# A change to a kernel

A Trainium2 kernel in Tile for eight cores. Each change is traced through the code before it is run; then its result is given, and at the end why.

## The inputs

From the reference program:

~~~python
D_MODEL = 2048
BATCH = 1
SEQ = 256
DEPTH = 2
HEAD_DIM = 128
BLOCK = 128
A_HEADS = D_MODEL // (2 * HEAD_DIM)
DILATED_GROUPS = ((128, 1), (512, 4), (2048, 16))
B_HEADS = D_MODEL // (2 * HEAD_DIM)
MLA_Q_LORA = 512
MLA_KV_LORA = 256
MLA_NOPE = 128
MLA_ROPE = 64
MLA_V = 128
C_HEADS = D_MODEL // HEAD_DIM
PEER_HEADS = 8
PEER_N_KEYS = 128
PEER_N_EXPERTS = PEER_N_KEYS * PEER_N_KEYS
PEER_TOPK = 16
PEER_QUERY_DIM = 256
PEER_HALF = PEER_QUERY_DIM // 2
PEER_CHUNK = 128
ROPE_THETA = 10000.0
LN_EPS = 1e-5
RMS_EPS = 1e-6
NEG_INF = -1e30
DN_ALPHA = (2 * DEPTH) ** 0.25
DN_BETA = (8 * DEPTH) ** -0.25
N_EVEN = (DEPTH + 1) // 2
N_ODD = DEPTH // 2
A_QKV = 3 * A_HEADS * HEAD_DIM
EVEN_IN = A_QKV + MLA_Q_LORA + MLA_KV_LORA + MLA_ROPE
EVEN_MIX = A_HEADS * HEAD_DIM + B_HEADS * MLA_V
ODD_IN = 3 * C_HEADS * HEAD_DIM
ODD_MIX = C_HEADS * HEAD_DIM
kernel_name = "hybrid_dilated_mla_stickbreak_peer_deepnorm"
_drawn_inputs = setup_float32
def setup_float32(seed: int = 0) -> dict:
    key = jax.random.key(0)
    ks = jax.random.split(key, 16)
    f32 = jnp.float32
    def nrm(k, shape, scale):
        return jax.random.normal(k, shape, f32) * scale
    return {
        "x": nrm(ks[0], (BATCH, SEQ, D_MODEL), 1.0),
        "a_w_in": nrm(ks[1], (N_EVEN, D_MODEL, EVEN_IN), D_MODEL ** -0.5),
        "b_q_norm": 1.0 + nrm(ks[2], (N_EVEN, MLA_Q_LORA), 0.01),
        "b_w_q_b": nrm(ks[3], (N_EVEN, MLA_Q_LORA, B_HEADS * (MLA_NOPE + MLA_ROPE)), MLA_Q_LORA ** -0.5),
        "b_kv_norm": 1.0 + nrm(ks[4], (N_EVEN, MLA_KV_LORA), 0.01),
        "b_w_kv_b": nrm(ks[5], (N_EVEN, MLA_KV_LORA, B_HEADS * (MLA_NOPE + MLA_V)), MLA_KV_LORA ** -0.5),
        "ab_w_out": nrm(ks[6], (N_EVEN, EVEN_MIX, D_MODEL), DN_BETA * EVEN_MIX ** -0.5),
        "c_w_in": nrm(ks[7], (N_ODD, D_MODEL, ODD_IN), D_MODEL ** -0.5),
        "c_w_out": nrm(ks[8], (N_ODD, ODD_MIX, D_MODEL), DN_BETA * ODD_MIX ** -0.5),
        "peer_w_query": nrm(ks[9], (DEPTH, D_MODEL, PEER_HEADS * PEER_QUERY_DIM), D_MODEL ** -0.5),
        "peer_sub_keys": nrm(ks[10], (DEPTH, PEER_HEADS, 2, PEER_N_KEYS, PEER_HALF), PEER_HALF ** -0.5),
        "peer_u": nrm(ks[11], (DEPTH, PEER_N_EXPERTS, D_MODEL), D_MODEL ** -0.5),
        "peer_v": nrm(ks[12], (DEPTH, PEER_N_EXPERTS, D_MODEL), DN_BETA),
        "ln_gain": 1.0 + nrm(ks[13], (DEPTH, 2, D_MODEL), 0.01),
        "ln_bias": nrm(ks[14], (DEPTH, 2, D_MODEL), 0.01),
    }
def setup_float32(seed=0):
    import zlib
    import numpy as np
    out = dict(_drawn_inputs(seed))
    spreads = {}
    factors = {'b_q_norm': 5.438, 'b_kv_norm': 4.971}
    for name, (base, spread) in spreads.items():
        noise = np.random.default_rng([zlib.crc32(name.encode()), seed]).standard_normal(out[name].shape)
        drawn = base * np.exp(spread * noise) if base else spread * noise
        out[name] = __import__('jax').numpy.asarray(drawn.astype(out[name].dtype))
    for name, factor in factors.items():
        out[name] = (out[name] * factor).astype(out[name].dtype)
    return out
def setup_inputs():
    return {k: jnp.asarray(v).astype(jnp.bfloat16) for k, v in setup_float32(0).items()}
~~~

## The kernel

This version passes the check below. Parts that the changes do not touch are left out, as marked.

~~~python
import math
from contextlib import ExitStack
import numpy as np
import ml_dtypes
import concourse.bass as bass
from concourse import mybir
BF = mybir.dt.bfloat16
HF = mybir.dt.float16
F32 = mybir.dt.float32
U32 = mybir.dt.uint32
AF = mybir.ActivationFunctionType
OP = mybir.AluOpType
AX = mybir.AxisListType
ALPHA = 4.0 ** 0.25
LN_EPS = 1e-5
RMS_EPS = 1e-6
NEG = -1e30
GROUPS = [list(range(8))]
CORES = ("core_a", "core_b", "hbm")
def input_shard_spec():
    return {
        "b_w_q_b": (None, None, CORES),
        "b_w_kv_b": (None, None, CORES),
        "c_w_out": (None, CORES, None),
        "peer_w_query": (None, None, CORES),
        "peer_sub_keys": (None, CORES, None, None, None),
        "peer_u": (None, CORES, None),
        "peer_v": (None, CORES, None),
    }
def _constants():
    t = np.arange(256)
    def tables(half):
        inv = 10000.0 ** (-np.arange(half, dtype=np.float64) / half)
        ang = (t[:, None].astype(np.float32) * inv[None, :].astype(np.float32)).astype(np.float64)
        return np.cos(ang), np.sin(ang)
    def by_chunk(a):
        return a.reshape(2, 128, -1).transpose(1, 0, 2).reshape(128, -1)
    ca, sa = tables(64)
    cm, sm = tables(32)
# ... lines 40 to 58 left out
LP=[None]
class Weave:
    COLUMN = 0.0665 / 128
    def __init__(self):
        self.now = self.dma = self.end = self.due = 0.0
        self.free = dict.fromkeys(("pe", "dve", "act", "pool"), 0.0)
        self.flags, self.chains = {}, []
        self.writes, self.reads, self.before, self.rings = {}, {}, {}, {}
        self.table = None
    def add(self, gen, prio):
        self.chains.append([prio, 0.0, None, gen])
        self.chains.sort(key=lambda c: c[0])
    def mark(self, name):
        print("MARK %-10s now %.1f -> %.1f" % (name, self.now+8.7, max(self.end,self.due)+8.7))
        self.flags[name] = max(self.end, self.due)
    def mark_at(self, name, t):
        self.flags[name] = t
    def load(self, name, cost):
        self.dma = max(self.dma, self.now + 1.3) + cost
        self.flags[name] = self.dma + 1.9
    @staticmethod
    def _span(ap):
        width = 4 if ap.dtype in (F32, U32) else 2
        lo = ap.offset
        hi = lo + sum(d[0] * (d[1] - 1) for d in list(ap.ap)[1:]) + 1
        return ap.tensor.name, lo * width, hi * width
    def _latest(self, table, ap, eng):
        name, lo, hi = self._span(ap)
        return max((t + (0.13 if e == eng else 0.17) for a, b, t, e in table.get(name, ()) if a < hi and lo < b), default=0.0)
    def _note(self, table, ap, t, eng):
        name, lo, hi = self._span(ap)
        table.setdefault(name, []).append((lo, hi, t, eng))
        del table[name][:-48]
    def slot(self, tag, name, bufs):
        ring = self.rings.setdefault(tag, [])
        ring.append(name)
        if len(ring) > bufs:
            self.before[name] = ring.pop(0)
    def last_use(self, name):
        return max((t for tab in (self.writes, self.reads) for _, _, t, _ in tab.get(name, ())), default=0.0)
    def room(self, tag, bufs):
        ring = self.rings.get(tag, ())
        return self.last_use(ring[0]) + 0.1 if len(ring) >= bufs else 0.0
    def issue(self, eng, op, args, kw):
# ... lines 103 to 136 left out
        self.end = max(self.end, t)
    def sent(self, name, dst, src):
        t = max(self.free["pool"], self._latest(self.writes, src, "pool"))
        self.free["pool"] = t + 0.06
        size = math.prod(dst.shape) * (4 if dst.dtype == F32 else 2)
        self.dma = max(self.dma, t + 0.35) + 1.46 * size / 524288
        self.flags["s_" + name] = t
        self.flags[name] = self.dma + 1.8
        print("MARK SENT_%-10s now %.1f sent %.1f dma %.1f -> %.1f" % (name, self.now+8.7, t+8.7, self.dma+8.7, self.flags[name]+8.7))
        self._note(self.writes, dst, self.dma + 1.8, "dma")
    def _due(self, c):
        t = c[1]
        for n in c[2] or ():
            if isinstance(n, float):
                t = max(t, n)
                continue
            if n not in self.flags:
                return None
            t = max(t, self.flags[n])
        return t
    def run(self):
        while self.chains:
            due = [(self._due(c), c) for c in self.chains]
            ready = [(t, c) for t, c in due if t is not None and t <= self.now]
            if not ready:
                ts = [t for t, c in due if t is not None]
                assert ts, [c[2] for c in self.chains]
                self.now = min(ts)
                continue
            self.due, c = ready[0]
            self.end = 0.0
            try:
                r = next(c[3])
            except StopIteration:
                self.chains.remove(c)
                continue
            self.now = max(self.now, self.free["pe"])
            print("PECE", LP[0], "%.2f" % (self.free["pe"] + 8.7), "0", c[0], c[3].__name__)
            if isinstance(r, tuple):
                c[1], c[2] = max(self.due, self.end), r
                continue
            t = max(self.due, self.end) if r.get("wait", True) else self.now
            c[1], c[2] = t + r.get("lat", 0.0), None
class Timed:
    def __init__(self, engine, weave, key):
        self.engine, self.weave, self.key = engine, weave, key
    def __getattr__(self, op):
        f = getattr(self.engine, op)
        def call(*args, **kw):
            r = f(*args, **kw)
            self.weave.issue(self.key, op, args, kw)
            return r
        return call
class Banks:
    def __init__(self, pool, weave, bufs):
        self.pool, self.weave, self.bufs = pool, weave, bufs
    def tile(self, shape, dtype, name, tag):
        t = self.pool.tile(shape, dtype, name=name, tag=tag)
        self.weave.slot(tag, t.tensor.name, self.bufs)
        return t
def kernel(tc, ins, outs):
    nc = tc.nc
    out = outs[0]
    pid = nc.sync.partition_id()
    const = _constants()
    id_d = nc.inline_tensor(const["id"], name="own_id")
# ... lines 203 to 205 left out
    CH = range(2)
    M = 0.0665
    U = dict
    W = Weave()
    T, V, S, G = (Timed(e, W, k) for e, k in ((nc.tensor, "pe"), (nc.vector, "dve"), (nc.scalar, "act"), (nc.gpsimd, "pool")))
    dep = mybir.DependencyInfo(mybir.DependencyClass.Sync, mybir.DependencyReason.DATA)
    with ExitStack() as es:
        cp = es.enter_context(tc.sbuf_pool(name="cp", bufs=1))
        xp = es.enter_context(tc.sbuf_pool(name="xp", bufs=1))
        utp = es.enter_context(tc.sbuf_pool(name="utp", bufs=16))
        stp = es.enter_context(tc.sbuf_pool(name="stp", bufs=10))
        usp = es.enter_context(tc.sbuf_pool(name="usp", bufs=3))
        bigp = es.enter_context(tc.sbuf_pool(name="bigp", bufs=4))
        pp = es.enter_context(tc.sbuf_pool(name="pp", bufs=1))
        lp = es.enter_context(tc.sbuf_pool(name="lp", bufs=1))
        w0_cm = tc.sbuf_pool(name="w0", bufs=1)
        w0 = w0_cm.__enter__()
        wp = None
        ps_t = Banks(es.enter_context(tc.psum_pool(name="ps_t", bufs=3)), W, 3)
        ps_m = Banks(es.enter_context(tc.psum_pool(name="ps_m", bufs=3)), W, 3)
        ps_s = Banks(es.enter_context(tc.psum_pool(name="ps_s", bufs=2)), W, 2)
        x_f = [xp.tile([128, 1024], F32, name=f"x_f{c}") for c in CH]
        ff = [xp.tile([128, 8, 256], HF, name=f"ff{c}") for c in CH]
        pr = [xp.tile([16, 8, 48], HF, name=f"pr{c}") for c in CH]
        gr = [xp.tile([128, 8, 256], HF, name=f"gr{c}") for c in CH]
        lat_f = [x_f[c][:, 0:832] for c in CH]
        x_all = [x_f[c][:].bitcast(HF).rearrange("p (r k t) -> p k r t", r=8, t=16) for c in CH]
        es.enter_context(tc.manual_schedule())
        last_pe = [None]
        def mm(o_, l_, r_, first, last):
            last_pe[0] = T.matmul(o_, l_, r_, start=first, stop=last)
            LP[0] = last_pe[0].ins.name
            return last_pe[0]
        def mmx(o_, l_, c, k, first, last):
            mm(o_.rearrange("p (r t) -> p r t", t=16), l_, x_all[c][:, k], first, last)
        a_w = ins["a_w_in"]
        idb_t = cp.tile([128, 128], BF, name="idb_t")
        nc.sync.dma_start(out=idb_t[:], in_=id_d[:, :])
        idb = idb_t[:]
        x_nat = []
        def load_x(c):
            t_ = bigp.tile([128, 2048], BF, name="x_nat", tag="big")
            nc.sync.dma_start(out=t_[:], in_=ins["x"][0, c * 128 : (c + 1) * 128, :])
            x_nat.append(t_)
        load_x(0)
        w_lat = utp.tile([128, 16, 104], BF, name="w_lat", tag="ut")
        nc.sync.dma_start(
            out=w_lat[:],
            in_=a_w[0, :, bass.ds(pid * 104 + 3072, 104)].rearrange("(k p) n -> p k n", p=128),
        )
        load_x(1)
        w_a = []
        def load_wa(s, after=None):
            t_ = utp.tile([128, 16, 128], BF, name="w_a", tag="ut")
            d = nc.sync.dma_start(
                out=t_[:],
                in_=a_w[0, :, bass.ds(pid * 128 + 1024 * s, 128)].rearrange("(k p) n -> p k n", p=128),
            )
            w_a.append(t_)
            if after is not None:
                tc.add_manual_dep(d.ins, after.ins.name, dep, reason="the latents go first")
            W.load(f"wa{s}", 2.9)
# ... lines 268 to 270 left out
        W.dma = 7.1
        cl, cd, ct = (cp.tile([128, const[n].shape[1]], F32, name="c_" + n) for n in ("lat", "dil", "late"))
        gains = w0.tile([6, 128], BF, name="gains")
        nc.gpsimd.dma_start(out=gains[0:4, :], in_=ins["b_q_norm"][0].rearrange("(c p) -> c p", p=128))
        nc.gpsimd.dma_start(out=gains[4:6, :], in_=ins["b_kv_norm"][0].rearrange("(c p) -> c p", p=128))
        ln_raw = w0.tile([128, 128], BF, name="ln_raw")
        nc.gpsimd.dma_start(out=ln_raw[0:64, :], in_=ins["ln_gain"].rearrange("l s (k p) -> (l s k) p", p=128))
        nc.gpsimd.dma_start(out=ln_raw[64:128, :], in_=ins["ln_bias"].rearrange("l s (k p) -> (l s k) p", p=128))
        wq_raw = w0.tile([128, 4, 192], BF, name="wq_raw")
        wkv_raw = w0.tile([128, 2, 256], BF, name="wkv_raw")
        x_own = usp.tile([128, 2048], BF, name="x_own", tag="uraw")
        cos_m, sin_m = (cl[:, i * 64 : i * 64 + 64].rearrange("p (c i) -> p c i", c=2) for i in range(2))
        idf_t = cp.tile([128, 128], F32, name="idf_t")
        idh_t = cp.tile([128, 128], HF, name="idh_t")
        idf, idh = idf_t[:], idh_t[:]
        V.tensor_copy(out=idf, in_=idb)
        V.tensor_copy(out=idh, in_=idb)
        mask_b = cl[:, 128:384].bitcast(BF).rearrange("p (c k) -> p c k", c=2)
        cos_a, sin_a = (cd[:, i * 128 : i * 128 + 128].rearrange("p (c i) -> p c i", c=2) for i in range(2))
        mask_a = cd[:, 256:768].rearrange("p (c k) -> p c k", c=2)
        tri = ct[:, 0:128]
        ones_t = cp.tile([128, 128], F32, name="ones_t")
        inv_t = cp.tile([128, 128], F32, name="inv_t")
# ... lines 294 to 296 left out
        iota4 = ct[:, 128:384].bitcast(HF).rearrange("p (n f) -> p n f", f=4)
        mask_c = ct[:, 384:640].bitcast(BF).rearrange("p (c k) -> p c k", c=2)
        half = cp.tile([128, 16], F32, name="half")
        V.memset(half[:], -0.5)
        pm_inv = cp.tile([128, 2], F32, name="pm_inv")
        V.memset(pm_inv[:, 0:1], 1.0 / 2048)
        V.memset(pm_inv[:, 1:2], -1.0 / 2048)
        euler = cp.tile([128, 16], F32, name="euler")
        V.memset(euler[:], math.e)
        cat = [pp.tile([128, 2, 128], HF, name=f"cat{c}") for c in CH]
        gT = cp.tile([128, 6], F32, name="gT")
        lnp = cp.tile([128, 2, 2, 2, 16], F32, name="lnp")
        lat = [w0.tile([128, 104], F32, name=f"lat{c}") for c in CH]
        wqb = utp.tile([128, 4, 192], F32, name="wqb", tag="ut")
        wkvb = utp.tile([128, 2, 256], F32, name="wkvb", tag="ut")
        qkT = w0.tile([128, 2, 256], HF, name="qkT")
        va = w0.tile([128, 2, 128], HF, name="va")
        rs = w0.tile([128, 2, 4], F32, name="rs")
        vb = w0.tile([128, 2, 128], HF, name="vb")
        mT = w0.tile([128, 2, 256], F32, name="mT")
        mR = w0.tile([64, 2, 256], F32, name="mR")
        slots = iter(range(99))
        all_recv = [b[c][:] for c in CH for b in (x_f, ff, pr, gr)]
        cc = es.enter_context(tc.collective(replica_groups=GROUPS, shared_outs=all_recv, sems=27))
        def send(to, dst, src, **pattern):
            W.sent(to, dst, src)
            sem = cc.sems[next(slots)]
            n = cc.remote_dma_broadcast_einops(dst, src, remote_sem=sem, **pattern)
            cc.wait_inc(sem, n, acquire=[dst])
        warm = cp.tile([128, 128], BF, name="warm")
        V.memset(warm[:], 0.0)
        xT = [None, None]
        xn = [None, None]
        hold = {}
        def start():
            for c in CH:
                yield (f"x{c}",)
                xT[c] = bigp.tile([128, 16, 128], BF, name="xT", tag="big")
                for g in range(2):
                    tp = ps_t.tile([128, 8, 128], BF, name="tp", tag="tp")
                    for i in range(8):
                        k = g * 8 + i
                        T.transpose(tp[:, i, :], x_nat[c][:, k * 128 : (k + 1) * 128], idb)
                    eng = V.tensor_copy if g == 0 else S.copy
                    eng(out=xT[c][:, g * 8 : g * 8 + 8, :], in_=tp[:])
                yield U()
                yield ("wlat",)
                pl = ps_m.tile([128, 104], F32, name="pl", tag="mm")
                for k in range(16):
                    mm(pl[:], xT[c][:, k, :], w_lat[:, k, :], k == 0, k == 15)
                hold[c] = V.tensor_copy(out=lat[c][:], in_=pl[:])
                send(f"lat{c}", lat_f[c].rearrange("p (r f) -> p r f", r=8), lat[c][:], repeat="R p f -> S p R f")
                W.mark(f"xT{c}")
                W.mark(f"held{c}")
                yield U()
            yield ("sm0",)
            tpp = ps_t.tile([128, 256], BF, name="tpp", tag="tp")
# ... lines 354 to 357 left out
            for c in range(4):
                if c < 2:
                    V.tensor_scalar(wqb[:, c, :], wq_raw[:, c, :], gT[:, c : c + 1], None, OP.mult)
                else:
                    S.activation(wqb[:, c, :], wq_raw[:, c, :], AF.Copy, scale=gT[:, c : c + 1])
# ... lines 363 to 366 left out
        def own_x():
            yield ("xo",)
            tpo = ps_t.tile([128, 16, 32], BF, name="tpo", tag="tp")
            for k in range(16):
                T.transpose(tpo[:, k, :], x_own[0:32, k * 128 : (k + 1) * 128], idb[0:32, 0:32])
            for c in CH:
                xn[c] = pp.tile([128, 16, 16], F32, name="xn", tag="xn", bufs=4)
                V.tensor_copy(out=xn[c][:], in_=tpo[:, :, c * 16 : c * 16 + 16])
            W.mark("xn")
            yield U()
        def softmax_av(c, z, mask, scale, v_b, dst, z_pe):
            w = 128 * (c + 1)
            s_ = w0.tile([128, 256], F32, name="s_", tag="s_", bufs=2)
            V.scalar_tensor_tensor(s_[:, :w], z, scale, mask[:, c, :w], OP.mult, OP.add)
            st = w0.tile([128, 4], F32, name="st", tag="sst", bufs=4)
            V.tensor_reduce(st[:, 1:2], s_[:, :w], axis=AX.X, op=OP.max, negate=True)
            S.activation(s_[:, :w], s_[:, :w], AF.Exp, bias=st[:, 1:2], scale=1.0, accum_out=st[:, 2:3])
            yield U()
            V.reciprocal(st[:, 3:4], st[:, 2:3])
            pb = w0.tile([128, 256], HF, name="pb", tag="pb", bufs=2)
            V.tensor_scalar(pb[:, :w], s_[:, :w], st[:, 3:4], None, OP.mult)
            yield U()
            tp_ = ps_t.tile([128, 2, 128], HF, name="tpa", tag="tp")
            pT = w0.tile([128, 2, 128], HF, name="pT", tag="pT", bufs=2)
            for kt in range(c + 1):
                T.transpose(tp_[:, kt, :], pb[:, kt * 128 : (kt + 1) * 128], idh)
            V.tensor_copy(out=pT[:, : c + 1], in_=tp_[:, : c + 1])
            yield U()
            po = ps_s.tile([128, 128], F32, name="po", tag="sm")
            for kt in range(c + 1):
                mm(po[:], v_b[:, kt, :], pT[:, kt, :], kt == 0, kt == c)
            S.copy(out=dst, in_=po[:])
            yield U()
        def dilated(c):
            pq = ps_m.tile([128, 2, 128], F32, name="pq", tag="mm")
            qk = w0.tile([128, 2, 2, 64], HF, name="qk", tag="qk", bufs=2)
            for s in range(3):
                yield (f"xT{c}", f"wa{s}") + (("dil0",) if c else ())
                if s == 2:
                    pq = ps_m.tile([128, 1, 128], F32, name="pqv", tag="mm")
# ... lines 407 to 415 left out
                yield ("rope",) + (("A0",) if c else ())
                by_half = lambda t: t.rearrange("p s (h i) -> p (s h) i", h=2)
                cb_ = cos_a[:, c, None, :].to_broadcast([128, 4, 64])
                sb_ = sin_a[:, c, None, :].to_broadcast([128, 4, 64])
                ra = w0.tile([128, 2, 2, 64], F32, name="ra", tag="ra")
                rb = w0.tile([128, 2, 2, 64], F32, name="rb", tag="rb")
                V.tensor_tensor(ra[:].rearrange("p s h i -> p (s h) i"), by_half(pq[:]), cb_, OP.mult)
                V.tensor_tensor(rb[:].rearrange("p s h i -> p (s h) i"), by_half(pq[:]), sb_, OP.mult)
                V.tensor_tensor(qk[:, :, 0, :], ra[:, :, 0, :], rb[:, :, 1, :], OP.subtract)
                V.tensor_tensor(qk[:, :, 1, :], rb[:, :, 0, :], ra[:, :, 1, :], OP.add)
# ... lines 426 to 429 left out
            tq = ps_t.tile([128, 2, 128], HF, name="tq", tag="tp")
            for s in range(2):
                T.transpose(tq[:, s, :], qk[:, s].rearrange("p h i -> p (h i)"), idh)
            S.copy(out=qkT[:, :, c * 128 : (c + 1) * 128], in_=tq[:])
            yield U()
            z = ps_s.tile([128, 256], F32, name="z", tag="sm")
# ... lines 436 to 439 left out
        def latent(c):
            yield (f"lat{c}", "wqb", "cl") + (("mla0",) if c else ())
            latv = lat_f[c]
            latT = bigp.tile([128, 6, 128], F32, name="latT", tag="big")
            for g in range(2):
                tl = ps_m.tile([128, 3, 128], F32, name="tl", tag="mm")
# ... lines 446 to 449 left out
            junk = w0.tile([128, 512], F32, name="junk", tag="junk")
# ... lines 451 to 458 left out
            pq = ps_m.tile([128, 192], F32, name="pq2", tag="mm")
            for i in range(4):
                mm(pq[:], latT[:, i, :], wqb[:, i, :], i == 0, i == 3)
            qk_ = w0.tile([128, 2, 192], F32, name="qk_", tag="qk_", bufs=2)
            S.activation(qk_[:, 0, 0:128], pq[:, 0:128], AF.Copy, scale=rs[:, c, 0:1])
            rr = w0.tile([128, 2, 64], F32, name="rr", tag="rr", bufs=2)
# ... lines 465 to 468 left out
            ra = w0.tile([128, 2, 2, 32], F32, name="rma", tag="rma")
            rb = w0.tile([128, 2, 2, 32], F32, name="rmb", tag="rmb")
            rr4, ra4, rb4 = rr[:].rearrange("p s (h i) -> p (s h) i", h=2), *(a[:].rearrange("p s h i -> p (s h) i") for a in (ra, rb))
            V.tensor_tensor(ra4, rr4, cb_, OP.mult)
            V.tensor_tensor(rb4, rr4, sb_, OP.mult)
            V.tensor_tensor(qk_[:, :, 128:160], ra[:, :, 0, :], rb[:, :, 1, :], OP.subtract)
            V.tensor_tensor(qk_[:, :, 160:192], rb[:, :, 0, :], ra[:, :, 1, :], OP.add)
            yield U(wait=False)
            pk = ps_m.tile([128, 256], F32, name="pk2", tag="mm")
# ... lines 478 to 483 left out
            tn = ps_m.tile([128, 2, 128], F32, name="tn", tag="mm")
            tr = ps_s.tile([128, 2, 128], F32, name="tr", tag="sm")
            for s in range(2):
                T.transpose(tn[:, s, :], qk_[:, s, 0:128], idf)
                T.transpose(tr[0:64, s, :], qk_[:, s, 128:192], idf)
            V.tensor_copy(out=mT[:, :, c * 128 : (c + 1) * 128], in_=tn[:])
            S.copy(out=mR[:, :, c * 128 : (c + 1) * 128], in_=tr[0:64])
            yield U()
            z = ps_s.tile([128, 256], F32, name="z", tag="sm")
# ... lines 493 to 499 left out
        def paced(name, cost, tile_, src):
            if free[0]:
                nc.sync.dma_start(out=tile_, in_=src)
                W.load(name, cost)
                return
            yield (W.dma - 1.7,)
            d = nc.sync.dma_start(out=tile_, in_=src)
            tc.add_manual_dep(d.ins, last_pe[0].ins.name, dep, reason="paced loads")
            W.load(name, cost)
        def load_cols(name, src, store, pool=None, tag="st"):
            v = src.rearrange("(k p) n -> p k n", p=128)
            tiles = []
            for h in range(2):
                tiles.append((pool or stp).tile([128, 8, 256], BF, name="w" + name[0], tag=tag))
                yield from paced(name if h else name + "h", 1.59, tiles[h][:], v[:, h * 8 : h * 8 + 8, :])
            store[name] = lambda k, a=0, b=256: tiles[k // 8][:, k % 8, a:b]
        def load_wo(l):
            wo[l] = []
            for i in range(2):
                wo[l].append(stp.tile([128, 2048], BF, name="w_o", tag="st"))
                src = ins["ab_w_out"][0, bass.ds(pid * 128 + 1024 * i, 128), :] if l == 0 else ins["c_w_out"][0, i * 128 : (i + 1) * 128, :]
                yield from paced(f"wo{l}" if i else f"wo{l}h", 1.59, wo[l][i][:], src)
        def load_wq(l):
            yield from load_cols(f"q{l}", ins["peer_w_query"][l], wgt)
            skT[l] = lp.tile([128, 2, 128], BF, name="skr", tag="skr", bufs=2)
            yield from paced(f"wq{l}", 0.4, skT[l][:], ins["peer_sub_keys"][l, 0].rearrange("s n k -> n s k"))
        raws = {}
        bias_row, spread, eight = [], [], []
        def load_u(l, e):
            pool, tag = (utp, "ut") if e < 4 or l and 7 <= e < 11 else (stp, "st") if 7 <= e < 11 else (usp, "uraw")
            raws[l, e] = pool.tile([128, 2048], BF, name="uraw", tag=tag)
            yield from paced(f"u{l}_{e}", 1.59, raws[l, e][:], ins["peer_u"][l, e * 128 : (e + 1) * 128, :])
        def load_v(l, j8):
            src = ins["peer_v"][l, :, j8 * 256 : (j8 + 1) * 256]
            yield from load_cols(f"v{l}_{j8}", src, wgt, *(() if j8 < 4 else (utp, "ut")))
        def load_wc(s_):
            yield from load_cols(f"c{s_}", ins["c_w_in"][0, :, bass.ds(pid * 256 + 2048 * s_, 256)], wgt)
        def loads():
            nc.sync.dma_start(out=cl[:], in_=lat_d[:, :])
            W.load("cl", 0.6)
            nc.sync.dma_start(out=wq_raw[:], in_=ins["b_w_q_b"][0].rearrange("(c p) n -> p c n", p=128))
            nc.sync.dma_start(out=wkv_raw[:], in_=ins["b_w_kv_b"][0].rearrange("(c p) n -> p c n", p=128))
            W.load("sm0", 1.5)
            yield ("held0",)
            load_wa(0, hold[0])
            yield ("held1",)
            load_wa(1, hold[1])
            nc.sync.dma_start(out=cd[:, 0:256], in_=dil_d[:, 0:256])
            W.load("rope", 0.4)
            load_wa(2)
            nc.sync.dma_start(out=cd[:, 256:768], in_=dil_d[:, 256:768])
            W.load("dil", 0.8)
            yield from load_u(0, 0)
            yield from load_wo(0)
            for c in CH:
                nc.sync.dma_start(out=x_own[c * 16 : c * 16 + 16, :], in_=ins["x"][0, bass.ds(pid * 16 + c * 128, 16), :])
            W.load("xo", 0.4)
            yield from load_u(0, 1)
            nc.sync.dma_start(out=ct[:], in_=late_d[:, :])
            W.load("late", 1.0)
            yield from load_u(0, 2)
# ... lines 561 to 579 left out
                        yield from load_wq(l)
                    if e == 8 and l == 0:
                        yield ("s_x00_0",)
                    if e == 6 and l == 0:
                        yield ("xn",)
                    if l and e >= 12:
                        yield ("in1_1",)
                        yield from load_v(1, e - 12)
                    if not l and e >= 12:
                        yield from load_v(0, e - 12)
                    turn = {11: 4, 12: 5, 13: 6, 14: 11, 15: 12}.get(e, -1)
                    if turn >= 0:
                        yield (f"tu{l}_{turn}",)
                    yield from load_u(l, e)
            yield ("H1_10",)
            bias_row.append(lp.tile([128, 256], BF, name="bias_row", tag="bias_row"))
            src = ins["ln_bias"][1, 1:2, :].rearrange("o (a n) -> o a n", n=256)
            nc.sync.dma_start(out=bias_row[0][:], in_=src.to_broadcast([16, 8, 256]))
            for c in CH:
                spread.append(stp.tile([128, 2, 8, 128], HF, name="spread", tag="st"))
                G.memset(spread[c][:], 0.0)
            eight.append(lp.tile([16, 128], F32, name="eight", tag="eight"))
            V.tensor_copy(out=eight[0][:].rearrange("t (s a) -> t s a", a=8), in_=idf[0:16, 0:16, None].to_broadcast([16, 16, 8]))
            W.load("brow", 0.3)
            for j8 in range(4, 8):
                yield from load_v(1, j8)
        def mix_out(c, l):
            part = bigp.tile([128, 8, 16, 16], HF, name="part", tag="big")
            pk = part[:].rearrange("p s k t -> p k s t")
            for g in range(4):
                po = ps_m.tile([128, 4, 128], F32, name="py", tag="mm")
                for kk in range(4):
                    k = g * 4 + kk
                    for i in range(2):
                        mm(po[:, kk, :], wo[l][i][:, k * 128 : (k + 1) * 128], cat[c][:, i, :], i == 0, i == 1)
                eng = S.copy if W.free["act"] + 0.48 < W.free["dve"] + 0.6 else V.tensor_copy
                eng(out=pk[:, g * 4 : g * 4 + 4], in_=po[:].rearrange("p k (s t) -> p k s t", t=16))
                if g == 3:
                    send(f"mix{l}_{c}", ff[c][:], part[:].rearrange("p s k t -> p s (k t)"), rearrange="R p S f -> S p R f")
                yield U(wait=g == 3)
            yield (f"mix{l}_{c}",)
        def layer_norm(c, l, which):
            yq = lp.tile([128, 2, 16, 16], F32, name="yq", tag="yq", bufs=2)
            fl = lambda a: a.rearrange("p k t -> p (k t)")
            last = (l, which) == (1, 1)
            on_pe = (l, which, c) in ((0, 0, 0), (1, 1, 1))
            rd = lp.tile([128, 2, 2, 16], F32, name="rd", tag="rd", bufs=2)
            if on_pe:
                parts = [slice(0, 8), slice(8, 16)]
                for h, ks in enumerate(parts):
                    if last:
                        yield (f"ff1_1{h}",)
                    hs = slice(h * 128, h * 128 + 128)
                    pf = ps_s.tile([128, 128], F32, name="pf", tag="sm")
                    for r in range(8):
                        mm(pf[:], idh, ff[c][:, r, hs], r == 0, r == 7)
                    V.scalar_tensor_tensor(fl(yq[:, 0])[:, hs], fl(xn[c][:])[:, hs], ALPHA, pf[:], OP.mult, OP.add)
                    V.tensor_tensor(fl(yq[:, 1])[:, hs], fl(yq[:, 0])[:, hs], fl(yq[:, 0])[:, hs], OP.mult)
                    V.tensor_reduce(rd[:, h], yq[:, :, ks].rearrange("p q k t -> p q t k"), axis=AX.X, op=OP.add)
                    if h == 0:
                        yield U(wait=False)
            else:
                parts = [slice(0, 16)]
                f_ = ff[c]
                V.tensor_tensor(f_[:, 0:4], f_[:, 0:4], f_[:, 4:8], OP.add)
                V.tensor_tensor(f_[:, 0:2], f_[:, 0:2], f_[:, 2:4], OP.add)
                V.tensor_tensor(fl(yq[:, 1]), f_[:, 0], f_[:, 1], OP.add)
                V.scalar_tensor_tensor(fl(yq[:, 0]), fl(xn[c][:]), ALPHA, fl(yq[:, 1]), OP.mult, OP.add)
                V.tensor_tensor(fl(yq[:, 1]), fl(yq[:, 0]), fl(yq[:, 0]), OP.mult)
                V.tensor_reduce(rd[:, 0], yq[:].rearrange("p q k t -> p q t k"), axis=AX.X, op=OP.add)
            yield U()
            pst = ps_s.tile([128, 32], F32, name="pst", tag="sm")
            def stat(o_, l_, r_):
                for h in range(len(parts)):
                    mm(o_, l_(h), r_(h), h == 0, h == len(parts) - 1)
            stat(pst[0:16, 16:18], lambda h: rd[:, h, 0, :], lambda h: pm_inv[:])
            stat(pst[0:16, 18:19], lambda h: rd[:, h, 1, :], lambda h: pm_inv[:, 0:1])
            stat(pst[:, 0:16], lambda h: inv, lambda h: rd[:, h, 0, :])
            ms = lp.tile([16, 4], F32, name="ms", tag="ms", bufs=2)
            yc = lp.tile([128, 16, 16], F32, name="yc", tag="yc", bufs=2)
            gain = lnp[:, 0, l, which, :, None].to_broadcast([128, 16, 16])
            mean = pst[:, None, 0:16].to_broadcast([128, 16, 16])
            V.tensor_scalar(ms[:, 2:3], pst[0:16, 16:17], pst[0:16, 17:18], pst[0:16, 18:19], OP.mult, OP.add)
            if last:
                G.tensor_scalar(ms[:, 2:3], ms[:, 2:3], 0.0, LN_EPS, OP.max, OP.add)
            else:
                V.tensor_scalar(ms[:, 2:3], ms[:, 2:3], 0.0, LN_EPS, OP.max, OP.add)
            G.tensor_tensor(ms[:, 3:4], ms[:, 2:3], half[0:16, 0:1], OP.pow)
            V.tensor_tensor(yc[:], yq[:, 0], mean, OP.subtract)
            if not last:
                V.tensor_tensor(yc[:], yc[:], gain, OP.mult)
                yield U()
                msg = lp.tile([128, 16, 16], HF, name="msg", tag="msg", bufs=2)
                pbc = ps_s.tile([128, 16], F32, name="pbc", tag="sm")
                mm(pbc[:], ms[:, 3:4].to_broadcast([16, 128]), idf[0:16, 0:16], True, True)
                bias = lnp[:, 1, l, which, :, None].to_broadcast([128, 16, 16])
                V.tensor_tensor(yc[:], yc[:], pbc[:, None, :].to_broadcast([128, 16, 16]), OP.mult)
                V.tensor_tensor(msg[:], yc[:], bias, OP.add)
                send(f"x{l}{which}_{c}", x_f[c][:].bitcast(HF).rearrange("p (r f) -> p r f", r=8), fl(msg[:]), repeat="R p f -> S p R f")
                xn[c] = pp.tile([128, 16, 16], F32, name="xn", tag="xn", bufs=4)
                V.tensor_tensor(xn[c][:], yc[:], bias, OP.add)
                yield U()
                yield (f"x{l}{which}_{c}",)
                return
            split = lambda a: a.rearrange("p (a b) t -> p b a t", b=2)
            for b in range(2):
                sp_ = spread[c][:, b]
                diag = bass.AP(sp_.tensor, sp_.offset, [list(sp_.ap)[0], [129, 8], [8, 16]])
                V.tensor_tensor(diag, split(yc[:])[:, b], split(gain)[:, b], OP.mult)
            yield U()
            ob = lp.tile([128, 256], BF, name="ob", tag="msg", bufs=2)
            pr_ = ps_s.tile([128, 1], F32, name="pbc", tag="sm")
            for b in range(2):
                cols = slice(b * 128, b * 128 + 128)
                to_ = ps_t.tile([128, 128], F32, name="tout", tag="tp")
                for a in range(8):
                    mm(to_[:], spread[c][:, b, a, :], idh, a == 0, a == 7)
                if b == 0:
                    mm(pr_[:], eight[0][:], ms[:, 3:4], True, True)
                V.scalar_tensor_tensor(ob[:, cols], to_[:], pr_[:], bias_row[0][:, cols], OP.mult, OP.add)
            dst = x_f[c][:].bitcast(BF).rearrange("p (r n) -> p r n", r=8)
            send(f"o{c}", dst, ob[:], repeat="R p f -> S p R f")
            nc.sync.dma_start(out=out[0, c * 128 : (c + 1) * 128, :].rearrange("(r t) (a n) -> (t a) r n", r=8, n=256), in_=dst)
            yield U()
            W.mark(f"out{c}")
        def route(l, c):
            yield (f"wq{l}", "skT" + str(l))
            pq = ps_m.tile([128, 2, 128], F32, name="pqq", tag="mm")
            for h in range(2):
                for k in range(16):
                    mmx(pq[:, h, :], wgt[f"q{l}"](k, h * 128, (h + 1) * 128), c, k, k == 0, k == 15)
            qT = wp.tile([128, 2, 128], HF, name="qT", tag="qT")
            S.copy(out=qT[:], in_=pq[:])
            W.mark(f"route{l}_{c}")
            yield U()
            s = wp.tile([128, 2, 128], F32, name="sc", tag="sc")
            psc = ps_s.tile([128, 2, 128], F32, name="psc", tag="sm")
            for h in range(2):
# ... lines 718 to 720 left out
            v = wp.tile([128, 2, 16], F32, name="v16", tag="v16", bufs=2)
            ix = wp.tile([128, 2, 16], U32, name="ix", tag="ix", bufs=2)
            cand = wp.tile([128, 16, 16], F32, name="cand", tag="cand", bufs=1)
            ts = wp.tile([128, 16], F32, name="ts", tag="ts", bufs=2)
            sel = wp.tile([128, 16], U32, name="sel", tag="sel", bufs=2)
            def top16(*jobs):
                alts = [wp.tile([128, n], F32, name="alt", tag=f"alt{n}", bufs=len(jobs)) for _, _, _, n in jobs]
                for vals, _, src, _ in jobs:
                    V.max(vals[:, 0:8], src)
                yield U()
                for vals, idx, src, _ in jobs:
                    V.max_index(idx[:, 0:8], vals[:, 0:8], src)
                for alt, (vals, _, src, _) in zip(alts, jobs):
                    V.match_replace(alt[:], vals[:, 0:8], src, -3.0e38)
                yield U()
                for alt, (vals, _, _, _) in zip(alts, jobs):
# ... lines 737 to 741 left out
            yield U()
            V.tensor_tensor(cand[:], v[:, 0, :, None].to_broadcast([128, 16, 16]), v[:, 1, None, :].to_broadcast([128, 16, 16]), OP.add)
            yield from top16((ts, sel, cand[:].rearrange("p a b -> p (a b)"), 256))
            msg = wp.tile([128, 3, 16], HF, name="pmsg", tag="pmsg", bufs=2)
            sm = wp.tile([128, 2], F32, name="smx", tag="smx", bufs=2)
            ex = wp.tile([128, 16], F32, name="ex", tag="ex", bufs=2)
# ... lines 748 to 750 left out
            ab = wp.tile([128, 2, 16], U32, name="ab", tag="ab", bufs=2)
            V.tensor_scalar(ab[:, 0], sel[:], 4, None, OP.logical_shift_right)
            V.tensor_scalar(ab[:, 1], sel[:], 15, None, OP.bitwise_and)
            abf = wp.tile([128, 2, 16], HF, name="abf", tag="abf", bufs=2)
            V.tensor_copy(out=abf[:], in_=ab[:])
            ixf = wp.tile([128, 2, 16], HF, name="ixf", tag="ixf", bufs=2)
            V.tensor_copy(out=ixf[:], in_=ix[:])
            iot = iota4[:, 0:16, 0]
            for d_ in range(2):
                oh = wp.tile([128, 16, 16], HF, name="oh", tag="oh", bufs=2)
                V.tensor_tensor(oh[:], abf[:, d_, :, None].to_broadcast([128, 16, 16]), iot[:, None, :].to_broadcast([128, 16, 16]), OP.is_equal)
                V.tensor_tensor(oh[:], oh[:], ixf[:, d_, None, :].to_broadcast([128, 16, 16]), OP.mult)
                with nc.allow_low_precision("one nonzero term, an integer below 128"):
                    V.tensor_reduce(msg[:, d_, :], oh[:], axis=AX.X, op=OP.add)
                yield U()
            yield U()
            V.reduce_sum(sm[:, 0:1], ex[:], axis=AX.X)
            V.reciprocal(sm[:, 1:2], sm[:, 0:1])
            V.tensor_scalar(msg[:, 2, :], ex[:], sm[:, 1:2], None, OP.mult)
            send(f"pr{l}_{c}", pr[c][:], msg[:].rearrange("p d j -> p (d j)"), rearrange="R (S t) f -> S t R f")
            yield U()
        hb = [None, None]
        def gate(l, c):
            yield (f"pr{l}_{c}",) + ((f"g{l}_0",) if c else ())
            prc = wp.tile([16, 3, 8, 16], HF, name="prc", tag="prc")
            V.tensor_copy(out=prc[:], in_=pr[c][:].rearrange("p r (d j) -> p d r j", d=3))
            yield U()
            tp_ = ps_t.tile([128, 3, 16], HF, name="tpr", tag="tp")
            for d_ in range(3):
                T.transpose(tp_[:, d_, :], prc[:, d_].rearrange("p r j -> p (r j)"), idh[0:16, 0:16])
            tri_ = wp.tile([128, 3, 4, 4], HF, name="prT", tag="prT", bufs=2)
            V.tensor_copy(out=tri_[:].rearrange("p d a f -> p d (a f)"), in_=tp_[:])
            yield U()
            ohs = []
            spread = lambda d_: tri_[:, d_, :, None, :].to_broadcast([128, 4, 128, 4])
            for d_ in range(2):
                oh = wp.tile([128, 4, 128, 4], HF, name="ohd", tag=f"ohd{d_}")
                V.tensor_tensor(oh[:], spread(d_), iota4[:, None, :, :].to_broadcast([128, 4, 128, 4]), OP.is_equal)
                yield U()
                if d_ == 0:
                    V.tensor_tensor(oh[:], oh[:], spread(2), OP.mult)
                    yield U()
                ohs.append(oh)
            gp = bigp.tile([128, 8, 16, 16], HF, name="gp", tag="big")
            for q in range(4):
                pg = ps_m.tile([128, 4, 128], F32, name="pg", tag="mm")
                for t in range(4):
                    mm(pg[:, t, :], ohs[1][:, q, :, t], ohs[0][:, q, :, t], True, True)
                dst = gp[:, :, :, q * 4 : q * 4 + 4].rearrange("p s i t -> p t s i")
                eng = S.copy if q % 2 else V.tensor_copy
                eng(out=dst, in_=pg[:].rearrange("p t (s i) -> p t s i", s=8))
                if q == 3:
                    send(f"gr{l}_{c}", gr[c][:], gp[:].rearrange("p s i t -> p s (i t)"), rearrange="R p S f -> S p R f")
                yield U(wait=q == 3)
            for h in range(2):
                yield (f"H{l}_{c}{h}", f"gr{l}_{c}")
                hv = hb[c][:, h * 8 : h * 8 + 8, :].rearrange("p i (r t) -> p r i t", t=16)
                gv = gr[c][:].rearrange("p r (i t) -> p r i t", t=16)[:, :, h * 8 : h * 8 + 8]
                V.tensor_tensor(hv, hv, gv, OP.mult)
                yield U()
            W.mark(f"g{l}_{c}")
        uts = {}
        def transpose_u(l):
            yield ("H0_11",) if l else ("A0",)
            for e in range(16):
# ... lines 816 to 820 left out
                uts[l, e] = utp.tile([128, 16, 128], BF, name="ut", tag="ut")
                for h in range(2):
                    yield (W.room("tp", 3),)
                    tp_ = ps_t.tile([128, 8, 128], BF, name="tu", tag="tp")
                    for i in range(8):
# ... lines 826 to 833 left out
        def keys_T(l):
            yield (f"wq{l}",)
            tp_ = ps_t.tile([128, 2, 128], BF, name="tsk", tag="tp")
            for h in range(2):
                T.transpose(tp_[:, h, :], skT[l][:, h, :], idb)
            skT[l] = lp.tile([128, 2, 128], BF, name="skT", tag="skT", bufs=2)
            V.tensor_copy(out=skT[l][:], in_=tp_[:])
            W.mark(f"skT{l}")
            yield U()
        def experts(l, c):
            yield (f"x{l}0_{c}",)
            hb[c] = bigp.tile([128, 16, 128], HF, name="hb", tag="big")
            for e in range(16):
                yield (f"tu{l}_{e}",)
                ph = ps_m.tile([128, 128], F32, name="ph", tag="mm")
# ... lines 849 to 855 left out
            part = bigp.tile([128, 8, 16, 16], HF, name="part", tag="big")
            for k in range(16):
                if k % 2 == 0:
                    yield (f"v{l}_{k // 2}",) + (("H1_11",) if (l, c, k) == (1, 0, 8) else ())
                pv = ps_m.tile([128, 128], F32, name="pv", tag="mm")
# ... lines 861 to 877 left out
        def in_proj(c):
            pv, pq = None, None
            for i in range(6):
                yield (f"c{i // 2}",)
                if i % 4 == 0:
                    po = ps_m.tile([128, 4, 128], F32, name="pqc", tag="mm")
# ... lines 884 to 886 left out
                if i == 3:
                    qk2[c] = wp.tile([128, 4, 128], HF, name="qk2", tag="qk2", bufs=2)
                    V.tensor_copy(out=qk2[c][:], in_=pq[:])
                if i == 5:
                    vT = wp.tile([128, 2, 128], HF, name="vT", tag="vT")
                    S.copy(out=vT[:], in_=pv[:, 0:2])
                yield U(wait=i == 5)
            tv = ps_t.tile([128, 2, 128], HF, name="tv", tag="tp")
# ... lines 895 to 898 left out
        def stick(c):
            nk = c + 1
            zm = wp.tile([128, 2, 2, 128], F32, name="zm", tag="zm")
            sp = wp.tile([128, 2, 2, 128], F32, name="sp", tag="sp")
            pz = ps_s.tile([128, 2, 2, 128], F32, name="pz", tag="sm")
# ... lines 904 to 911 left out
            pc = ps_s.tile([128, 2, 2, 128], F32, name="pc", tag="sm")
# ... lines 913 to 918 left out
            at = wp.tile([128, 2, 2, 128], HF, name="at", tag="at")
            S.activation(at[:, :nk], zm[:, :nk], AF.Exp)
            yield U()
            po = ps_s.tile([128, 2, 128], F32, name="po", tag="sm")
# ... lines 923 to 944 left out
        def swap():
            nonlocal wp
            yield ("A0", "A1", "B0", "B1", "xn")
            w0_cm.__exit__(None, None, None)
            wp = es.enter_context(tc.sbuf_pool(name="wp", bufs=1, reuse_waits="tile"))
            v2[0] = wp.tile([128, 2, 256], HF, name="v2")
            W.mark("begun")
# ... lines 952 to 966 left out
        def bulk(c):
            for l in range(2):
                yield from experts(l, c)
        def bulk_u():
            for l in range(2):
                yield from transpose_u(l)
        def keep_warm(until, pool=ps_s, tag="sm", gap=0.11):
            while until not in W.flags:
                pw = pool.tile([128, 128], F32, name="pw", tag=tag)
                mm(pw[:], warm[:], warm[:], True, True)
                W.free["pe"] += gap
                yield U(wait=False)
        def keep_warm_last():
            yield ("V1_1",)
            yield from keep_warm("out1", ps_m, "mm", 0.05)
# ... lines 982 to 988 left out
~~~

## The check

Each version is built for the chip and then run in the instruction-level simulator with its race detector on. The run must end, and the outputs must be finite and agree with the reference within bounds. A version can fail by a data race, a semaphore race, a deadlock, NaN or inf, wrong values, a read of memory that it has not written, or a refusal by the build. The simulator fills memory that was never written with NaN and refuses most reads of bytes that still belong to an earlier tile. Tile gives a tile its slot at its first write; tiles of one tag take their slots in the order in which the code first writes them, while other ready work may be reordered; a deadlock over slots is found when the kernel is built.

## Change 1, to the kernel above

~~~diff
--- before.py
+++ after.py
@@ -317,7 +317,7 @@
         mR = w0.tile([64, 2, 256], F32, name="mR")
         slots = iter(range(99))
         all_recv = [b[c][:] for c in CH for b in (x_f, ff, pr, gr)]
-        cc = es.enter_context(tc.collective(replica_groups=GROUPS, shared_outs=all_recv, sems=27))
+        cc = es.enter_context(tc.collective(replica_groups=GROUPS, shared_outs=all_recv, sems=29))
         def send(to, dst, src, **pattern):
             W.sent(to, dst, src)
             sem = cc.sems[next(slots)]
@@ -592,14 +592,14 @@
                         yield (f"tu{l}_{turn}",)
                     yield from load_u(l, e)
             yield ("H1_10",)
-            bias_row.append(lp.tile([128, 256], BF, name="bias_row", tag="bias_row"))
-            src = ins["ln_bias"][1, 1:2, :].rearrange("o (a n) -> o a n", n=256)
-            nc.sync.dma_start(out=bias_row[0][:], in_=src.to_broadcast([16, 8, 256]))
-            for c in CH:
-                spread.append(stp.tile([128, 2, 8, 128], HF, name="spread", tag="st"))
-                G.memset(spread[c][:], 0.0)
-            eight.append(lp.tile([16, 128], F32, name="eight", tag="eight"))
-            V.tensor_copy(out=eight[0][:].rearrange("t (s a) -> t s a", a=8), in_=idf[0:16, 0:16, None].to_broadcast([16, 16, 8]))
+            bias_row.append(stp.tile([64, 512], BF, name="bias_row", tag="st"))
+            src = ins["ln_bias"][1, 1:2, :].rearrange("o (a n) -> o a n", n=512)
+            nc.sync.dma_start(out=bias_row[0][:], in_=src.to_broadcast([16, 4, 512]))
+            sp_ = stp.tile([128, 2, 2, 2, 4, 64], HF, name="spread", tag="st")
+            G.memset(sp_[:], 0.0)
+            spread.extend(sp_[:, c] for c in CH)
+            eight.append(lp.tile([16, 64], F32, name="eight", tag="eight"))
+            V.tensor_copy(out=eight[0][:].rearrange("t (s a) -> t s a", a=4), in_=idf[0:16, 0:16, None].to_broadcast([16, 16, 4]))
             W.load("brow", 0.3)
             for j8 in range(4, 8):
                 yield from load_v(1, j8)
@@ -628,7 +628,7 @@
                 parts = [slice(0, 8), slice(8, 16)]
                 for h, ks in enumerate(parts):
                     if last:
-                        yield (f"ff1_1{h}",)
+                        yield (f"ff1_1{h}", "V1_1")
                     hs = slice(h * 128, h * 128 + 128)
                     pf = ps_s.tile([128, 128], F32, name="pf", tag="sm")
                     for r in range(8):
@@ -681,25 +681,28 @@
                 yield U()
                 yield (f"x{l}{which}_{c}",)
                 return
-            split = lambda a: a.rearrange("p (a b) t -> p b a t", b=2)
-            for b in range(2):
-                sp_ = spread[c][:, b]
-                diag = bass.AP(sp_.tensor, sp_.offset, [list(sp_.ap)[0], [129, 8], [8, 16]])
-                V.tensor_tensor(diag, split(yc[:])[:, b], split(gain)[:, b], OP.mult)
-            yield U()
-            ob = lp.tile([128, 256], BF, name="ob", tag="msg", bufs=2)
-            pr_ = ps_s.tile([128, 1], F32, name="pbc", tag="sm")
-            for b in range(2):
-                cols = slice(b * 128, b * 128 + 128)
-                to_ = ps_t.tile([128, 128], F32, name="tout", tag="tp")
-                for a in range(8):
-                    mm(to_[:], spread[c][:, b, a, :], idh, a == 0, a == 7)
-                if b == 0:
+            split = lambda a: a.rearrange("p (a h b) t -> p h b a t", h=2, b=2)
+            for h in range(2):
+                sp_ = spread[c][:, h]
+                dims = list(sp_.ap)
+                diag = bass.AP(sp_.tensor, sp_.offset, [dims[0], [256, 2], [65, 4], [4, 16]])
+                V.tensor_tensor(diag, split(yc[:])[:, h], split(gain)[:, h], OP.mult)
+            yield U()
+            yield ("V1_1",)
+            pr_ = ps_s.tile([64, 1], F32, name="pbc", tag="sm")
+            for h in range(2):
+                to_ = ps_t.tile([64, 256], F32, name="tout", tag="tp")
+                for b in range(2):
+                    for a in range(4):
+                        mm(to_[:, b * 128 : b * 128 + 128], spread[c][:, h, b, a, :], idh, a == 0, a == 3)
+                if h == 0:
                     mm(pr_[:], eight[0][:], ms[:, 3:4], True, True)
-                V.scalar_tensor_tensor(ob[:, cols], to_[:], pr_[:], bias_row[0][:, cols], OP.mult, OP.add)
-            dst = x_f[c][:].bitcast(BF).rearrange("p (r n) -> p r n", r=8)
-            send(f"o{c}", dst, ob[:], repeat="R p f -> S p R f")
-            nc.sync.dma_start(out=out[0, c * 128 : (c + 1) * 128, :].rearrange("(r t) (a n) -> (t a) r n", r=8, n=256), in_=dst)
+                ob = lp.tile([64, 256], BF, name="ob", tag="msg", bufs=2)
+                V.scalar_tensor_tensor(ob[:], to_[:], pr_[:], bias_row[0][:, h * 256 : h * 256 + 256], OP.mult, OP.add)
+                dst = ff[c][0:64].bitcast(BF) if h else x_f[c][0:64].bitcast(BF).rearrange("p (r n) -> p r n", r=8)
+                send(f"o{c}{h}", dst, ob[:], repeat="R p f -> S p R f")
+                rows = out[0, c * 128 : (c + 1) * 128, :].rearrange("(r t) (a h n) -> (t a) h r n", r=8, h=2, n=256)
+                nc.sync.dma_start(out=rows[:, h], in_=dst)
             yield U()
             W.mark(f"out{c}")
         def route(l, c):
~~~

### Trace

1. The hunks in order.
 - `sems=27` becomes `sems=29`.
 - `bias_row` moves from `lp` to `stp` tag "st", [64,512] BF. Two `spread` tiles become one [128,2,2,2,4,64] HF. `eight` becomes [16,64].
 - The PE layer norm of (1,1,1) also yields on "V1_1".
 - The final stage is split by h: `diag` pattern, [64,256] PSUM `to_` (tag "tp"), [64,1] `pr_` (tag "sm"), two `ob` (tag "msg").
 - Each c now has two sends, into `x_f[c][0:64]` and `ff[c][0:64]`, and two output DMAs.

2. Semaphores: do 29 cover the sends? Printed sends are lat 2, mix 4, x 6, pr 4, gr 4 and o 2, which is 22. The old constant 27 leaves 5 for the expert sends, whose lines are left out. The flag `ff1_1{h}` fits two halves for (1,1) and one each for the other three, which is 5. The o sends go from 2 to 4, so 27+2=29. `next(slots)` reaches index 28. Closed.

3. Slots in "st": the old code took two (`spread` twice) and the new code takes two (`bias_row`, `sp_`). Bytes per partition: `sp_` is 2·2·2·4·64=2048 elements, 4096 B, equal to a [128,8,256] BF weight tile. `bias_row` takes 1024 B of its slot. `lp` shrinks. The bias DMA is now the one that waits for a slot of ten tiles back. With `v1_0..3` taking eight tiles, that is about a late `uraw` of layer 1, whose transposes precede `H1_10`. The loads between are partly left out, but no printed line makes that release depend on the bias.

4. Diagonal: `spread[c]` is `sp_[:, c]`, and `[:, h]` gives strides b 256, a 64, column 1. The pattern `[256, 2], [65, 4], [4, 16]` puts (b,a,t) at 256b+65a+4t, which is row a, column 4t+a. First: (0,0,0) at 0. Middle: (1,2,5) at 256+130+20=406, which is b=1, a=2, column 22=4·5+2. Last: (1,3,15) at 256+195+60=511, the final element of the half. `split` reads k=4a+2h+b as p h b a t, and `[:, h]` gives [128,2,4,16], matching. The zeros come from `G.memset(sp_[:], 0.0)` on the same tile, written before the diagonal. That operand names five free dims over contiguous storage. Whether the builder merges them is not printed, and no verdict rests on it.

5. Matmuls: lhsT [128,64] against `idh` [128,128] gives [64,128]; row 4t+a holds feature a·512+h·256+b·128+p. `bias_row` row 4t+a, columns h·256.., holds the same features. `eight` column 4s+a selects token s, so `pr_` row 4t+a is the factor of token t. The output view `(t a) h r n` has t stride 2048 and a stride 512, and 4·512=2048, so the pair merges. `rows[:, h]` is [64,8,256], as is `dst` in both cases. Values agree.

6. PSUM: does the b=1 group, starting with `start=True`, spoil b=0 in the same bank? The Trainium skill's PSUM page states that a first matmul clears bits over the bank and not data. The b=0 group (a=0..3) has already ended, so its 128 columns stay. `pr_` lies in another pool's bank. Each `to_` is 1024 B. Closed.

7. "V1_1": can the new yields stall emission? `keep_warm_last` already yields on that name, and its mark lies in left-out lines of `experts`. `experts(1, 1)` needs x10_1, the tu1 flags, g1_1 and v flags, none produced by the final norm. No cycle shows.

8. "msg" slots: four `ob` of 512 B through two buffers; the third waits for the send of the first to have read it. That is local and finite.

9. `x_f[c]` as destination of `o{c}0`: may a peer write it while this core still reads? Its last readers are the x matmuls of `route` and `experts` of layer 1. A peer sends `o{c}0` only after its norm has consumed ff parts from all eight cores, and each ff part follows that core's expert work on the same x. The order passes through the received ff semaphores.

10. `ff[c]` as destination of `o{c}1`: does the same argument hold? The readers of `ff[c]` are now the final norm itself: `mm(pf[:], idh, ff[c][:, r, hs], ...)` for c=1, and for c=0 `V.tensor_tensor(f_[:, 0:4], f_[:, 0:4], f_[:, 4:8], OP.add)`, which also writes. Take core R fast and core S slow at c=1. S has sent its two ff parts; R has all eight, runs pf for r=0..7, statistics, `to_`, and issues `o11` into S's `ff[1][0:64]`, columns R·256..R·256+255. S may not yet have issued `pf` for h=0, whose lhs/rhs read all 128 partitions, row R included.

11. What could order it? A signal from S after its read of `ff[1]` and before R's send is needed. S's next sends are `o10` and `o11`. R's `ob` for h=1 depends on R's own `to_`, `pr_` and `bias_row`; none reads the incoming `o10`. `cc.wait_inc(sem, n, acquire=[dst])` names `dst`, the x_f half, so by its form it holds accesses to that buffer, not to `ff`. "V1_1" is an emission flag on the sender and says nothing of S's progress. Local write-after-read tracking on R covers R's own `ff[1]` only.

12. Earlier reuse of `ff[c]` differs. Each norm's x message is sent after reading ff, and the next ff writer needs that x from all cores, so every read is acknowledged. The final norm has no such round trip before `o{c}1`. For c=0 the tail also waits on emission of V1_1, which orders R's PE work and gives no completion of S's DVE reads.

13. Weighing: shapes, counts, banks and slots close. The riskiest access, the remote write of `o{c}1` into `ff[c][0:64]`, stays unordered against a peer's reads on the printed lines. The only thing that could close it is an unseen handshake inside the collective object. The forecast is a data race across cores.

Verdict before the run: it fails with a data race (chance of passing: 27 in 100).

### Result

The version failed with a data race.

~~~text
concourse.bass_interp.WorkerRaceCondition: Worker process crashed during simulation: 1 (exit code 1), 2 (exit code 1), 3 (exit code 1), 4 (exit code 1), 5 (exit code -15), 6 (exit code 1), 7 (exit code -9)
Worker 1 raised bass_rust.RaceCondition: Multi-core race on ff0_134: prior op issued by core 0, current op issued by core 5 (detected on core 0)
WRITE(ff0_134) without proper synchronization with prior op READ(ff0_134) which is core 0 DVE instruction #350, but this WRITE is only synchronized with core 0 DVE instructions through #347.
Prior Instruction I-4869 : DVE TensorTensor wait:S[DMAHOSTGEN3_88]>=96 out=[dt.float16@ff0_134_set:[[2048, 128], [1, 1024]]] in=[dt.float16@ff0_134_set:[[2048, 128], [1, 1024]], dt.float16@ff0_134_set+1024:[[2048, 128], [1, 1024]]] op=AluOpType.add  update:S[DVE_88]++1 layer=timed_kernel
Current Instruction I-5134 :  PL RemoteDMABroadcastHostgenTriggerAnt wait:S[DVE_88]>=361 out=[dt.bfloat16@ff0_134_set:[[2048, 64], [1, 2048]]] in=[dt.bfloat16@ob_5132_set:[[256, 64], [1, 256]]] contiguous_bytes=512 remote_sem=127 remote_sem_name=collective_26_88 local_sem_update=SyncUpdate(sync_type='semaphore', id=153, ant_name='DMAHOSTGEN3_88', update_mode='sem-add-imm', update_value=16, update_reg=None) src_stride_d=0 src_stride_i=262144 src_stride_j=0 dst_stride_s=512 dst_stride_i=262144 dst_stride_j=0 dim_i=64 dim_j=1 dst_shared=False cce=0 cce_dtype=0 replica_group_size=8 port_peer_only= [cut]
Prior Instruction Traceback:
File "kernel.py", line 990, in kernel
W.run()
File "kernel.py", line 169, in run
r = next(c[3])
File "kernel.py", line 947, in chunk
yield from layer_norm(c, 1, 1)
File "kernel.py", line 644, in layer_norm
V.tensor_tensor(f_[:, 0:4], f_[:, 0:4], f_[:, 4:8], OP.add)
File "kernel.py", line 186, in call
r = f(*args, **kw)
Current Instruction Tr
~~~

## Trying a fix

Step 10 found it, at c=0 here: core 5's `o01` (`collective_26_88`) overwrites `ff0_134`, unordered after core 0's add, DVE #350; synchronization reaches only #347. The repair needs a destination whose last read precedes core 0's ff part: `gr[c]`, read by `gate`. One line cures both c.

~~~diff
--- before.py
+++ after.py
@@ -700,5 +700,5 @@
                 ob = lp.tile([64, 256], BF, name="ob", tag="msg", bufs=2)
                 V.scalar_tensor_tensor(ob[:], to_[:], pr_[:], bias_row[0][:, h * 256 : h * 256 + 256], OP.mult, OP.add)
-                dst = ff[c][0:64].bitcast(BF) if h else x_f[c][0:64].bitcast(BF).rearrange("p (r n) -> p r n", r=8)
+                dst = gr[c][0:64].bitcast(BF) if h else x_f[c][0:64].bitcast(BF).rearrange("p (r n) -> p r n", r=8)
                 send(f"o{c}{h}", dst, ob[:], repeat="R p f -> S p R f")
                 rows = out[0, c * 128 : (c + 1) * 128, :].rearrange("(r t) (a h n) -> (t a) h r n", r=8, h=2, n=256)
~~~

Core S reads `gr[c]` into `hb[c]`; its ff part likely rests on both halves of `hb[c]`, and a peer sends `o{c}1` only after receiving every ff part. `gr[c]` has the shape and dtype of `ff[c]`, is in `all_recv`, and costs no space or semaphore. The slot number 26 fits a total of 29. The risks are a left-out late use of `gr[c]` and a fault in the output stage that the race hid; both look small. Chance of passing: 87 in 100.

The patched version passed the check.

The run bears out `gr[c]` as the destination for both c: no race is reported and the values agree. It times nothing, and the patched version was not run on a chip. The patch cures the fault and gives up nothing of the change, with no added wait. That each ff part rests on both halves of `hb[c]` was inferred from left-out lines. Partitions 64:128 of `x_f[c]` may be another place, likely also last used before the ff parts; some of their reader lines are left out.

## Why change 1 failed

A push into a peer's buffer must be ordered after that peer's earlier reads and writes of the same bytes; this follows from the message and the code. `cc.wait_inc` with `acquire=[dst]` holds the receiver's own later accesses, not the peer's push into `dst`.

The starting kernel has the same add but wrote outputs only into `x_f`. There, the arrival of every core's `ff` part orders the earlier reads, although some reader lines are left out.

On a chip no printed line or run shows the write overtaking the read, and none rules it out.

The trace in hindsight. The forecast was right. Steps 10 to 12 decided it. Step 10 used c=1 as its example, and step 12 covers the reported c=0 ("gives no completion of S's DVE reads").

Step 3 is false: "a late `uraw` of layer 1" holds no "st" slot. `load_u` gives "st" only to layer 0's e 7 to 10; for layer 1, e 0 to 3 and 7 to 10 go to "ut" and the rest to "uraw".

Steps 2 and 9 leaned on left-out lines. `collective_26` fits step 2: with 29 slots, the four output sends likely take 25 to 28 and `o01` takes 26. The first result settles step 13's doubt about an unseen handshake. The patched version's pass fits the steps that closed the slots, the diagonal and the banks.

To carry over. When a change gives a pushed message a new landing buffer, list the peers' last reads and writes of those bytes, and find a message, or a chain of messages, that each peer starts after those accesses and that must reach the pusher before it sends.
